# A change to a kernel

A Trainium2 kernel in Tile. Each change is traced through the code before it is run; then its result is given, and at the end why.

## The inputs

From the reference program:

~~~python
D_MODEL = 1024
BATCH = 1
SEQ = 512
DEPTH = 2
HEAD_DIM = 64
RET_HEADS = 8
DIL_HEADS = 8
SB_HEADS = D_MODEL // HEAD_DIM
RET_WIDTH = RET_HEADS * HEAD_DIM
DIL_WIDTH = DIL_HEADS * HEAD_DIM
SB_WIDTH = SB_HEADS * HEAD_DIM
HYB_IN = 4 * RET_WIDTH + 3 * DIL_WIDTH
D_FF = 2816
BLOCK = 128
RET_CHUNK = 128
RET_ROPE_THETA = 10000.0
ROPE_THETA = 500000.0
ROPE_DIM = HEAD_DIM // 4
DILATED_PATTERNS = ((128, 1), (512, 4), (2048, 16))
NORM_EPS = 1e-6
GN_EPS = 1e-5
N_EVEN = (DEPTH + 1) // 2
N_ODD = DEPTH // 2
kernel_name = "hybrid_retention_dilated_stickbreaking_macaron"
_drawn_inputs = setup_inputs
def setup_inputs(seed: int = 0) -> dict:
    key = jax.random.key(seed)
    ks = jax.random.split(key, 16)
    f32 = jnp.float32
    def gain(k, shape):
        return 1.0 + 0.02 * jax.random.normal(k, shape, f32)
    def dense(k, shape, fan_in):
        return jax.random.normal(k, shape, f32) * (fan_in ** -0.5)
    return {
        'x': jax.random.normal(ks[0], (BATCH, SEQ, D_MODEL), f32),
        'ffn1_norm': gain(ks[1], (DEPTH, D_MODEL)),
        'ffn1_w_in': dense(ks[2], (DEPTH, D_MODEL, 2 * D_FF), D_MODEL),
        'ffn1_w_out': dense(ks[3], (DEPTH, D_FF, D_MODEL), D_FF),
        'mix_norm': gain(ks[4], (DEPTH, D_MODEL)),
        'ffn2_norm': gain(ks[5], (DEPTH, D_MODEL)),
        'ffn2_w_in': dense(ks[6], (DEPTH, D_MODEL, 2 * D_FF), D_MODEL),
        'ffn2_w_out': dense(ks[7], (DEPTH, D_FF, D_MODEL), D_FF),
        'hyb_w_in': dense(ks[8], (N_EVEN, D_MODEL, HYB_IN), D_MODEL),
        'ret_gn': gain(ks[9], (N_EVEN, RET_WIDTH)),
        'hyb_w_out': dense(ks[10], (N_EVEN, RET_WIDTH + DIL_WIDTH, D_MODEL), RET_WIDTH + DIL_WIDTH),
        'sb_w_in': dense(ks[11], (N_ODD, D_MODEL, 3 * SB_WIDTH), D_MODEL),
        'sb_w_out': dense(ks[12], (N_ODD, SB_WIDTH, D_MODEL), SB_WIDTH),
        'final_norm': gain(ks[13], (D_MODEL,)),
    }
def setup_inputs(seed=0):
    import zlib
    import numpy as np
    out = dict(_drawn_inputs(seed))
    spreads = {}
    factors = {'ffn1_norm': 4.032, 'ffn2_norm': 5.363, 'ret_gn': 25.967, 'final_norm': 7.548}
    for name, (base, spread) in spreads.items():
        noise = np.random.default_rng([zlib.crc32(name.encode()), seed]).standard_normal(out[name].shape)
        drawn = base * np.exp(spread * noise) if base else spread * noise
        out[name] = __import__('jax').numpy.asarray(drawn.astype(out[name].dtype))
    for name, factor in factors.items():
        out[name] = (out[name] * factor).astype(out[name].dtype)
    return out
~~~

## The kernel

This version passes the check below.

~~~python
from contextlib import ExitStack
import numpy as np
import concourse.bass as bass
import concourse.tile as tile
from concourse import mybir
from concourse._compat import with_exitstack
F32 = mybir.dt.float32
F32R = mybir.dt.float32r
AF = mybir.ActivationFunctionType
ALU = mybir.AluOpType
P = 128
SEQ = 512
D = 1024
DFF = 2816
KC = D // P
FC = DFF // P
NB = SEQ // P
DH = 64
NEG = -1.0e30
NORM_EPS = 1e-6
GN_EPS = 1e-5
@with_exitstack
def trunk(ctx: ExitStack, tc: tile.TileContext, a: dict, out: bass.AP):
    nc = tc.nc
    cpool = ctx.enter_context(tc.tile_pool(name="cpool", bufs=1))
    wraw = ctx.enter_context(tc.tile_pool(name="wraw", bufs=3))
    whi = ctx.enter_context(tc.tile_pool(name="whi", bufs=3))
    wlo = ctx.enter_context(tc.tile_pool(name="wlo", bufs=3))
    hpool = ctx.enter_context(tc.tile_pool(name="hpool", bufs=1))
    big = ctx.enter_context(tc.tile_pool(name="big", bufs=22))
    tmp = ctx.enter_context(tc.tile_pool(name="tmp", bufs=12))
    psa = ctx.enter_context(tc.tile_pool(name="psa", bufs=4, space=bass.MemoryType.PSUM))
    pst = ctx.enter_context(tc.tile_pool(name="pst", bufs=4, space=bass.MemoryType.PSUM))
    count = [0]
    def nm(s):
        count[0] += 1
        return f"{s}_{count[0]}"
    def T(shape=(P, SEQ), dt=F32):
        return tmp.tile(list(shape), dt, tag="tmp", name=nm("tmp"))
    def B(shape, dt):
        return big.tile(list(shape), dt, tag="big", name=nm("big"))
    def ACC():
        return psa.tile([P, SEQ], F32, tag="acc", name=nm("acc"))
    def ATT():
        return pst.tile([P, SEQ], F32, tag="att", name=nm("att"))
    def f32(ap):
        return ap.bitcast(F32)
    act = {"set": None, "load": None, "used": []}
    nosync = mybir.DependencyInfo(mybir.DependencyClass.NoSync, mybir.DependencyReason.DATA)
    def act_set(name):
        if act["set"] == name:
            return
        ld = nc.scalar.preload_act_table_set(name)
        for i in act["used"]:
            tc.add_manual_dep(ld.ins, i.name, nosync, reason="table set order")
        act.update(set=name, load=ld.ins, used=[])
    def func(o, i, f, **kw):
        r = nc.scalar.activation(out=o, in_=i, func=f, **kw)
        tc.add_manual_dep(r.ins, act["load"].name, nosync, reason="table set order")
        act["used"].append(r.ins)
        return r
    LNEXP = "natural_log_exp_and_others"
    SILU = "silu_and_others"
    def const(name, cols, dt=F32):
        t = cpool.tile([P, cols], F32, tag=name, name=name)
        nc.sync.dma_start(t, a[name])
        return t
    def const_r(name, cols):
        t = cpool.tile([P, cols], F32R, tag=name, name=name)
        raw = T((P, cols))
        nc.sync.dma_start(raw, a[name])
        nc.vector.tensor_copy(t, raw)
        return t
    gains = const("gains", 60)
    x = []
    for c in range(KC):
        t = hpool.tile([P, SEQ], F32, tag=f"x{c}", name=f"x{c}")
        nc.sync.dma_start(t, a["xT"][c])
        x.append(t)
    ones_ms = const("ones_ms", P)
    bd = const("bd", P)
    ident = const("ident", P)
    ident_r = const_r("ident", P) if False else None
    eps_n = cpool.tile([P, 1], F32, tag="eps_n", name="eps_n")
    nc.vector.memset(eps_n, NORM_EPS)
    eps_g = cpool.tile([P, 1], F32, tag="eps_g", name="eps_g")
    nc.vector.memset(eps_g, GN_EPS)
    one = cpool.tile([P, 1], F32, tag="one", name="one")
    nc.vector.memset(one, 1.0)
    lo_turn = [0]
    def weight(src, cols):
        raw = wraw.tile([P, 1024], F32, tag="wraw", name=nm("wraw"))
        hi = whi.tile([P, 1024], F32R, tag="whi", name=nm("whi"))
        lo = wlo.tile([P, 1024], F32R, tag="wlo", name=nm("wlo"))
        nc.sync.dma_start(raw[:, :cols], src)
        nc.scalar.copy(out=hi[:, :cols], in_=raw[:, :cols])
        nc.gpsimd.tensor_tensor(out=lo[:, :cols], in0=raw[:, :cols], in1=f32(hi[:, :cols]), op=ALU.subtract)
        return hi, lo
    def mm3(ps, whl, col, rhs_hi, rhs_lo, first, last):
        h, l = whl
        nc.tensor.matmul(ps, h[:, col:col + P], rhs_hi, start=first, stop=False)
        nc.tensor.matmul(ps, h[:, col:col + P], rhs_lo, start=False, stop=False)
        nc.tensor.matmul(ps, l[:, col:col + P], rhs_hi, start=False, stop=last)
    def split(hi, lo, src):
        nc.scalar.copy(out=hi, in_=src)
        nc.vector.tensor_tensor(out=lo, in0=src, in1=f32(hi), op=ALU.subtract)
    hh = [hpool.tile([P, 2, SEQ], F32R, tag=f"h{c}", name=f"h{c}") for c in range(KC)]
    def rstd(ps, eps, eps_t):
        act_set(LNEXP)
        l = T()
        func(l, ps, AF.Ln, bias=eps_t)
        r0 = T()
        func(r0, l, AF.Exp, scale=-0.5)
        b = T()
        nc.vector.scalar_tensor_tensor(out=b, in0=ps, scalar=eps, in1=r0, op0=ALU.add, op1=ALU.mult)
        nc.vector.scalar_tensor_tensor(out=b, in0=b, scalar=-0.5, in1=r0, op0=ALU.mult, op1=ALU.mult)
        r = T()
        nc.vector.scalar_tensor_tensor(out=r, in0=b, scalar=1.5, in1=r0, op0=ALU.add, op1=ALU.mult)
        return r
    def norm_chunk(c, gcol, ss, want_h=True):
        g = gains[:, gcol + c:gcol + c + 1]
        if want_h:
            hi, lo = hh[c][:, 0, :], hh[c][:, 1, :]
            nc.scalar.activation(out=hi, in_=x[c], func=AF.Copy, scale=g)
            nc.vector.scalar_tensor_tensor(out=lo, in0=x[c], scalar=g, in1=f32(hi), op0=ALU.mult, op1=ALU.subtract)
        if c == 0:
            nc.scalar.activation(out=ss, in_=x[c], func=AF.Square)
        else:
            s = T()
            nc.scalar.activation(out=s, in_=x[c], func=AF.Square)
            nc.vector.tensor_add(out=ss, in0=ss, in1=s)
    def norm_r(ss):
        ps = ATT()
        nc.tensor.matmul(ps, ones_ms, ss, start=True, stop=True)
        return rstd(ps, NORM_EPS, eps_n)
    def norm_start():
        return hpool.tile([P, SEQ], F32, tag="ss", name=nm("ss"))
    rt = [hpool.tile([P, SEQ], F32, tag=f"r{i}", name=f"r{i}") for i in range(1)]
    def proj_tile(src, ps):
        w = weight(src, D)
        for k in range(KC):
            mm3(ps, w, k * P, hh[k][:, 0, :], hh[k][:, 1, :], k == 0, k == KC - 1)
    def out_proj(wsrc, n, chunks, scale, gcol, want_h=True):
        ss = norm_start()
        pieces = []
        left, at = n, 0
        while left:
            m = min(left, 8 if left % 7 or left > 14 else 7)
            pieces.append((at, m))
            at, left = at + m, left - m
        for d in range(KC):
            ps = ACC()
            for p0, m in pieces:
                w = weight(wsrc[d][:, p0 * P:(p0 + m) * P], m * P)
                for j in range(m):
                    f = p0 + j
                    mm3(ps, w, j * P, chunks[f][:, 0, :], chunks[f][:, 1, :], f == 0, f == n - 1)
            nc.vector.scalar_tensor_tensor(out=x[d], in0=ps, scalar=scale, in1=x[d], op0=ALU.mult, op1=ALU.add)
            norm_chunk(d, gcol, ss, want_h)
        return ss
    def ffn(ss, w_in, w_out, gcol_next, want_h=True):
        r = norm_r(ss)
        act_set(SILU)
        us = []
        for f in range(FC):
            pg, pu = ACC(), ACC()
            proj_tile(w_in[f], pg)
            t1 = T()
            nc.vector.tensor_mul(out=t1, in0=pg, in1=r)
            s = T()
            func(s, t1, AF.Silu)
            proj_tile(w_in[FC + f], pu)
            t2 = T()
            nc.vector.tensor_mul(out=t2, in0=pu, in1=r)
            nc.vector.tensor_mul(out=t2, in0=t2, in1=s)
            u = B((P, 2, SEQ), F32R)
            split(u[:, 0, :], u[:, 1, :], t2)
            us.append(u)
        return out_proj(w_out, FC, us, 0.5, gcol_next, want_h)
    def token_r(r):
        pt = ATT()
        for t in range(NB):
            nc.tensor.transpose(pt[:, t * P:(t + 1) * P], r[:, t * P:(t + 1) * P], ident)
        rtm = T((P, NB))
        nc.vector.tensor_copy(rtm, pt.rearrange("p (b c) -> p b c", c=P)[:, :, 0])
        return rtm
    def values(wsrc, rtm):
        pv = [ACC() for _ in range(NB)]
        for u in range(4):
            h, l = weight(wsrc[u], 1024)
            for kk in range(2):
                k = 2 * u + kk
                wh, wl = h[:, kk * 512:kk * 512 + 512], l[:, kk * 512:kk * 512 + 512]
                for t in range(NB):
                    hi, lo = hh[k][:, 0, t * P:(t + 1) * P], hh[k][:, 1, t * P:(t + 1) * P]
                    nc.tensor.matmul(pv[t], hi, wh, start=k == 0, stop=False)
                    nc.tensor.matmul(pv[t], hi, wl, start=False, stop=False)
                    nc.tensor.matmul(pv[t], lo, wh, start=False, stop=k == KC - 1)
        vs = []
        for t in range(NB):
            v = B((P, 8, 2, DH), F32R)
            src = pv[t].rearrange("p (h d) -> p h d", d=DH)
            rc = rtm[:, t:t + 1]
            nc.scalar.activation(out=v[:, :, 0, :], in_=src, func=AF.Copy, scale=rc)
            nc.vector.scalar_tensor_tensor(out=v[:, :, 1, :], in0=src, scalar=rc, in1=f32(v[:, :, 0, :]),
                                           op0=ALU.mult, op1=ALU.subtract)
            vs.append(v)
        return vs
    def qk3(ps, st, st_sl, mv, mv_sl, base, last=True):
        rows = slice(base, base + DH)
        nc.tensor.matmul(ps, st[rows, 0, st_sl], mv[rows, 0, mv_sl], start=True, stop=False)
        nc.tensor.matmul(ps, st[rows, 0, st_sl], mv[rows, 1, mv_sl], start=False, stop=False)
        nc.tensor.matmul(ps, st[rows, 1, st_sl], mv[rows, 0, mv_sl], start=False, stop=last)
    def pv_mm(po, v, hd, j, ahl, n, first, last):
        st = v[:, hd, :, :].rearrange("p a d -> p (a d)")
        nc.tensor.matmul(po[:, SEQ - n:], st, ahl[:, 0, :n], start=first, stop=False, skip_group_check=True)
        nc.tensor.matmul(po[:, SEQ - n:], st, ahl[:, 1, :n], start=False, stop=last, skip_group_check=True)
    def fold(o, po, base):
        t = T()
        oth = DH - base
        nc.scalar.copy(out=t[base:base + DH, :], in_=po[oth:oth + DH, :])
        nc.vector.tensor_add(out=o[base:base + DH, :], in0=po[base:base + DH, :], in1=t[base:base + DH, :])
    def qk_plain(src, rr):
        ps = ACC()
        proj_tile(src, ps)
        y = T()
        nc.vector.tensor_mul(out=y, in0=ps, in1=rr)
        q = B((P, 2, SEQ), F32R)
        split(q[:, 0, :], q[:, 1, :], y)
        return q
    def qk_rot(src, cs, mask):
        ps = ACC()
        proj_tile(src, ps)
        sh = T()
        nc.vector.stream_shuffle(sh, ps, mask)
        t1 = T()
        nc.vector.tensor_mul(out=t1, in0=ps, in1=cs[:, 0, :])
        nc.gpsimd.tensor_tensor(out=sh, in0=sh, in1=cs[:, 1, :], op=ALU.mult)
        nc.vector.tensor_add(out=t1, in0=t1, in1=sh)
        q = B((P, 2, SEQ), F32R)
        split(q[:, 0, :], q[:, 1, :], t1)
        return q
    def rot_tables(name, r):
        cs = B((P, 2, SEQ), F32)
        nc.sync.dma_start(cs.rearrange("p a t -> p (a t)"), a[name])
        for i in range(2):
            nc.gpsimd.tensor_tensor(out=cs[:, i, :], in0=cs[:, i, :], in1=r, op=ALU.mult)
        return cs
    def hybrid(ss, gcol_next):
        r = norm_r(ss)
        rtm = token_r(r)
        act_set(SILU)
        gates = []
        for p in range(4):
            ps = ACC()
            proj_tile(a["hyb_g"][p], ps)
            g = T()
            nc.vector.tensor_mul(out=g, in0=ps, in1=r)
            if p % 2 == 0:
                gg = B((P, 2, SEQ), F32)
            gates.append(gg[:, p % 2, :])
            func(gates[-1], g, AF.Silu)
        act_set(LNEXP)
        rv = values(a["hyb_rv"], rtm)
        rot_r = rot_tables("rot_ret", r)
        sw_r = [(i + 16) % 32 for i in range(32)]
        rot_d = rot_tables("rot_dil", r)
        sw_d = [i + 8 if i < 8 else i - 8 if i < 16 else i for i in range(32)]
        outs = []
        for p in range(4):
            q = qk_rot(a["hyb_rq"][p], rot_r, sw_r)
            k = qk_rot(a["hyb_rk"][p], rot_r, sw_r)
            dec = B((P, 2, SEQ), F32)
            nc.sync.dma_start(dec.rearrange("p a t -> p (a t)"), a["decay"][p])
            o = T()
            for e in range(2):
                po = ATT()
                for j in range(NB):
                    n = SEQ - j * P
                    ps = ATT()
                    qk3(ps[:, :n], k, slice(j * P, j * P + P), q, slice(j * P, SEQ), e * DH)
                    t = T()
                    nc.vector.tensor_mul(out=t[:, :n], in0=ps[:, :n], in1=dec[:, e, :n])
                    ah = B((P, 2, SEQ), F32R)
                    split(ah[:, 0, :n], ah[:, 1, :n], t[:, :n])
                    pv_mm(po, rv[j], 2 * p + e, j, ah, n, j == 0, j == NB - 1)
                fold(o, po, e * DH)
            mu = ATT()
            nc.tensor.matmul(mu, bd, o, start=True, stop=True)
            nc.vector.tensor_sub(out=o, in0=o, in1=mu)
            sq = T()
            nc.scalar.activation(out=sq, in_=o, func=AF.Square)
            var = ATT()
            nc.tensor.matmul(var, bd, sq, start=True, stop=True)
            rs = rstd(var, GN_EPS, eps_g)
            nc.vector.scalar_tensor_tensor(out=rs, in0=rs, scalar=gains[:, 56 + p:57 + p], in1=gates[p],
                                           op0=ALU.mult, op1=ALU.mult)
            nc.vector.tensor_mul(out=o, in0=o, in1=rs)
            oo = B((P, 2, SEQ), F32R)
            split(oo[:, 0, :], oo[:, 1, :], o)
            outs.append(oo)
        dv = values(a["hyb_dv"], rtm)
        dmask = B((P, SEQ), F32)
        nc.sync.dma_start(dmask, a["dmask"])
        for p in range(4):
            q = qk_rot(a["hyb_dq"][p], rot_d, sw_d)
            k = qk_rot(a["hyb_dk"][p], rot_d, sw_d)
            o = T()
            for e in range(2):
                pt = []
                pns = []
                for i in range(NB):
                    n = (i + 1) * P
                    ps = ATT()
                    qk3(ps[:, :n], q, slice(i * P, n), k, slice(0, n), e * DH)
                    s = T()
                    m = T((P, 1))
                    nc.vector.scalar_tensor_tensor(out=s[:, :n], in0=ps[:, :n], scalar=0.125,
                                                   in1=dmask[:, SEQ - n:], op0=ALU.mult, op1=ALU.add)
                    nc.vector.tensor_reduce(out=m, in_=s[:, :n], axis=mybir.AxisListType.X, op=ALU.max,
                                            negate=True)
                    den = T((P, 1))
                    func(s[:, :n], s[:, :n], AF.Exp, bias=m, accum_out=den)
                    rd = T((P, 1))
                    nc.vector.reciprocal(rd, den)
                    nc.gpsimd.tensor_scalar(s[:, :n], s[:, :n], rd, None, op0=ALU.mult)
                    pns.append(s)
                po = ATT()
                for j in range(NB):
                    n = SEQ - j * P
                    pt = ATT()
                    for i in range(j, NB):
                        nc.tensor.transpose(pt[:, (i - j) * P:(i - j + 1) * P], pns[i][:, j * P:j * P + P], ident)
                    ah = B((P, 2, SEQ), F32R)
                    split(ah[:, 0, :n], ah[:, 1, :n], pt[:, :n])
                    pv_mm(po, dv[j], 2 * p + e, j, ah, n, j == 0, j == NB - 1)
                fold(o, po, e * DH)
            oo = B((P, 2, SEQ), F32R)
            split(oo[:, 0, :], oo[:, 1, :], o)
            outs.append(oo)
        return out_proj(a["hyb_o"], 8, outs, 1.0, gcol_next)
    tri = const_r("tri", P)
    nones = const_r("nones", P)
    idr = const_r("ident", P) if False else cpool.tile([P, P], F32R, tag="idr", name="idr")
    nc.vector.tensor_copy(idr, ident)
    cmask = const_r("cmask", P)
    def stick(ss, gcol_next):
        r = norm_r(ss)
        rtm = token_r(r)
        r8 = hpool.tile([P, SEQ], F32, tag="r8", name="r8")
        nc.scalar.mul(out=r8, in_=r, mul=0.125)
        act_set(LNEXP)
        vs = [values(a["sb_v"][g], rtm) for g in range(2)]
        outs = []
        for p in range(8):
            q = qk_plain(a["sb_q"][p], r8)
            k = qk_plain(a["sb_k"][p], r)
            o = T()
            for e in range(2):
                sps = {}
                zs = {}
                po = ACC()
                for j in reversed(range(NB)):
                    n = SEQ - j * P
                    z = ATT()
                    zs[j] = z
                    qk3(z[:, :n], k, slice(j * P, j * P + P), q, slice(j * P, SEQ), e * DH, last=False)
                    nc.tensor.matmul(z[:, :P], idr, cmask, start=False, stop=True)
                    t = T()
                    nc.scalar.activation(out=t[:, :n], in_=z[:, :n], func=AF.Abs)
                    func(t[:, :n], t[:, :n], AF.Exp, scale=-1.0)
                    func(t[:, :n], t[:, :n], AF.Ln, bias=one)
                    nc.vector.scalar_tensor_tensor(out=t[:, :n], in0=z[:, :n], scalar=0.0, in1=t[:, :n],
                                                   op0=ALU.max, op1=ALU.add)
                    sp = B((P, 2, SEQ), F32R)
                    split(sp[:, 0, :n], sp[:, 1, :n], t[:, :n])
                    sps[j] = sp
                    for jj in range(NB - 1, j, -1):
                        m = SEQ - jj * P
                        for c in range(2):
                            nc.tensor.matmul(z[:, n - m:n], nones, sps[jj][:, c, :m], start=False, stop=False,
                                             skip_group_check=True)
                    for c in range(2):
                        nc.tensor.matmul(z[:, :n], tri, sp[:, c, :n], start=False, stop=c == 1,
                                         skip_group_check=True)
                    w = T()
                    func(w[:, :n], z[:, :n], AF.Exp)
                    ah = B((P, 2, SEQ), F32R)
                    split(ah[:, 0, :n], ah[:, 1, :n], w[:, :n])
                    sps[("a", j)] = ah
                for j in range(NB):
                    pv_mm(po, vs[p // 4][j], (2 * p + e) % 8, j, sps[("a", j)], SEQ - j * P, j == 0, j == NB - 1)
                fold(o, po, e * DH)
            oo = B((P, 2, SEQ), F32R)
            split(oo[:, 0, :], oo[:, 1, :], o)
            outs.append(oo)
        return out_proj(a["sb_o"], 8, outs, 1.0, gcol_next)
    ss = norm_start()
    for c in range(KC):
        norm_chunk(c, 0, ss)
    for l in range(2):
        ss = ffn(ss, a["f1_in"][l], a["f1_out"][l], 24 * l + 8)
        ss = (hybrid if l == 0 else stick)(ss, 24 * l + 16)
        ss = ffn(ss, a["f2_in"][l], a["f2_out"][l], 24 * (l + 1), want_h=l == 0)
    r = norm_r(ss)
    for c in range(KC):
        y = T()
        nc.vector.scalar_tensor_tensor(out=y, in0=x[c], scalar=gains[:, 48 + c:49 + c], in1=r,
                                       op0=ALU.mult, op1=ALU.mult)
        nc.sync.dma_start(out[c], y)
def _constants():
    f = np.float32
    i = np.arange(P)
    c = {}
    c["ones_ms"] = np.full((P, P), 1.0 / D, f)
    c["bd"] = ((i[:, None] // DH == i[None, :] // DH) / DH).astype(f)
    c["ident"] = np.eye(P, dtype=f)
    c["tri"] = np.where(i[:, None] >= i[None, :], f(-1), f(0)).astype(f)
    c["nones"] = np.full((P, P), -1, f)
    c["cmask"] = np.where(i[:, None] < i[None, :], f(0), f(NEG)).astype(f)
    t = np.arange(SEQ, dtype=f)
    def angles(half, theta):
        inv = f(1.0) / (f(theta) ** (np.arange(half, dtype=f) / f(half)))
        return t[None, :] * inv[:, None].astype(f)
    ang = angles(32, 10000.0)
    cos, sin = np.cos(ang), np.sin(ang)
    rows_c, rows_s = np.zeros((P, SEQ), f), np.zeros((P, SEQ), f)
    for p in range(P):
        g, j = (p % DH) // 32, p % 32
        rows_c[p] = cos[g * 16 + j % 16]
        rows_s[p] = sin[g * 16 + j % 16] * (-1 if j < 16 else 1)
    c["rot_ret"] = np.concatenate([rows_c, rows_s], 1)
    ang = angles(8, 500000.0)
    cos, sin = np.cos(ang), np.sin(ang)
    rows_c, rows_s = np.ones((P, SEQ), f), np.zeros((P, SEQ), f)
    for p in range(P):
        j = p % DH
        if j < 16:
            rows_c[p] = cos[j % 8]
            rows_s[p] = sin[j % 8] * (-1 if j < 8 else 1)
    c["rot_dil"] = np.concatenate([rows_c, rows_s], 1)
    d = np.arange(SEQ)[None, :] - i[:, None]
    dec = np.zeros((8, P, SEQ), np.float64)
    for h in range(8):
        lg = np.log1p(-(2.0 ** (-5.0 - h)))
        dec[h] = np.where(d >= 0, np.exp(np.maximum(d, 0) * lg) * DH ** -0.5, 0.0)
    c["decay"] = dec.reshape(4, 2, P, SEQ).transpose(0, 2, 1, 3).reshape(4, P, 2 * SEQ).astype(f)
    dist = i[:, None] + (SEQ - P) - np.arange(SEQ)[None, :]
    mult = ((dist <= 128).astype(int) + (dist % 4 == 0) * (dist <= 512) + (dist % 16 == 0) * (dist <= 2048)) * (dist >= 0)
    c["dmask"] = np.where(mult > 0, np.log(np.maximum(mult, 1)), NEG).astype(f)
    return {k: np.ascontiguousarray(v, dtype=f) for k, v in c.items()}
def _layout(i):
    def g(n):
        return np.asarray(i[n])
    def cols(w):
        n = w.shape[-1] // P
        return np.ascontiguousarray(w.reshape(KC, P, n, P).transpose(2, 1, 0, 3).reshape(n, P, D))
    def rows(w):
        n = w.shape[0] // P
        return np.ascontiguousarray(w.reshape(n, P, KC, P).transpose(2, 1, 0, 3).reshape(KC, P, n * P))
    def vals(w):
        return np.ascontiguousarray(w.reshape(4, 2, P, 512).transpose(0, 2, 1, 3).reshape(4, P, 1024))
    o = {"xT": np.ascontiguousarray(g("x")[0].T.reshape(KC, P, SEQ))}
    for n, s in (("f1", "ffn1"), ("f2", "ffn2")):
        w = g(s + "_w_in")
        o[n + "_in"] = np.stack([cols(w[l]) for l in range(2)])
        w = g(s + "_w_out")
        o[n + "_out"] = np.stack([rows(w[l]) for l in range(2)])
    w = g("hyb_w_in")[0]
    e = np.arange(DH)
    half = np.where(e % 32 < 16, (e // 32) * 16 + e % 32, 32 + (e // 32) * 16 + e % 32 - 16)
    perm = (np.arange(8)[:, None] * DH + half[None, :]).reshape(-1)
    o["hyb_rq"] = cols(w[:, :512][:, perm])
    o["hyb_rk"] = cols(w[:, 512:1024][:, perm])
    o["hyb_rv"] = vals(w[:, 1024:1536])
    o["hyb_g"] = cols(w[:, 1536:2048])
    o["hyb_dq"] = cols(w[:, 2048:2560])
    o["hyb_dk"] = cols(w[:, 2560:3072])
    o["hyb_dv"] = vals(w[:, 3072:3584])
    o["hyb_o"] = rows(g("hyb_w_out")[0])
    w = g("sb_w_in")[0]
    o["sb_q"] = cols(w[:, :1024])
    o["sb_k"] = cols(w[:, 1024:2048])
    o["sb_v"] = np.stack([vals(w[:, 2048:2560]), vals(w[:, 2560:])])
    o["sb_o"] = rows(g("sb_w_out")[0])
    def gc(v):
        return v.reshape(-1, P).T
    f1, mx, f2 = g("ffn1_norm"), g("mix_norm"), g("ffn2_norm")
    parts = []
    for l in range(2):
        parts += [gc(f1[l]), gc(mx[l]), gc(f2[l])]
    parts += [gc(g("final_norm")), gc(g("ret_gn")[0])]
    o["gains"] = np.ascontiguousarray(np.concatenate(parts, 1))
    return o
def kernel(**inputs):
    import concourse.bacc as _bacc
    from concourse.bass_utils import run_bass_kernel_spmd as _run
    arrays = {**_layout(inputs), **_constants()}
    nc = _bacc.Bacc("TRN2", target_bir_lowering=False, num_devices=1)
    args = {
        n: nc.dram_tensor(n, v.shape, mybir.dt.from_np(v.dtype), kind="ExternalInput").ap()
        for n, v in arrays.items()
    }
    out = nc.dram_tensor("outT", (KC, P, SEQ), F32, kind="ExternalOutput").ap()
    with tile.TileContext(nc) as tc:
        trunk(tc, args, out)
    r = _run(nc, [arrays], core_ids=[0])
    got = r.results[0]["outT"]
    return np.ascontiguousarray(got.reshape(D, SEQ).T)[None]
~~~

## The check

Each version is built for the chip and then run in the instruction-level simulator with its race detector on. The run must end, and the outputs must be finite and agree with the reference within bounds. A version can fail by a data race, a semaphore race, a deadlock, NaN or inf, wrong values, a read of memory that it has not written, or a refusal by the build. The simulator fills memory that was never written with NaN and refuses most reads of bytes that still belong to an earlier tile. Tile gives a tile its slot at its first write; tiles of one tag take their slots in the order in which the code first writes them, while other ready work may be reordered; a deadlock over slots is found when the kernel is built.

## Change 1, to the kernel above

~~~diff
--- before.py
+++ after.py
@@ -29,8 +29,8 @@
     hpool = ctx.enter_context(tc.tile_pool(name="hpool", bufs=1))
     big = ctx.enter_context(tc.tile_pool(name="big", bufs=22))
     tmp = ctx.enter_context(tc.tile_pool(name="tmp", bufs=12))
-    psa = ctx.enter_context(tc.tile_pool(name="psa", bufs=4, space=bass.MemoryType.PSUM))
-    pst = ctx.enter_context(tc.tile_pool(name="pst", bufs=4, space=bass.MemoryType.PSUM))
+    psa = ctx.enter_context(tc.tile_pool(name="psa", bufs=3, space=bass.MemoryType.PSUM))
+    pst = ctx.enter_context(tc.tile_pool(name="pst", bufs=5, space=bass.MemoryType.PSUM))
     count = [0]
     def nm(s):
         count[0] += 1
@@ -80,7 +80,6 @@
     ones_ms = const("ones_ms", P)
     bd = const("bd", P)
     ident = const("ident", P)
-    ident_r = const_r("ident", P) if False else None
     eps_n = cpool.tile([P, 1], F32, tag="eps_n", name="eps_n")
     nc.vector.memset(eps_n, NORM_EPS)
     eps_g = cpool.tile([P, 1], F32, tag="eps_g", name="eps_g")
@@ -103,6 +102,9 @@
         nc.tensor.matmul(ps, l[:, col:col + P], rhs_hi, start=False, stop=last)
     def split(hi, lo, src):
         nc.scalar.copy(out=hi, in_=src)
+        nc.vector.tensor_tensor(out=lo, in0=src, in1=f32(hi), op=ALU.subtract)
+    def split_pool(hi, lo, src):
+        nc.gpsimd.tensor_copy(out=hi, in_=src)
         nc.vector.tensor_tensor(out=lo, in0=src, in1=f32(hi), op=ALU.subtract)
     hh = [hpool.tile([P, 2, SEQ], F32R, tag=f"h{c}", name=f"h{c}") for c in range(KC)]
     def rstd(ps, eps, eps_t):
@@ -135,7 +137,6 @@
         return rstd(ps, NORM_EPS, eps_n)
     def norm_start():
         return hpool.tile([P, SEQ], F32, tag="ss", name=nm("ss"))
-    rt = [hpool.tile([P, SEQ], F32, tag=f"r{i}", name=f"r{i}") for i in range(1)]
     def proj_tile(src, ps):
         w = weight(src, D)
         for k in range(KC):
@@ -181,54 +182,69 @@
         pt = ATT()
         for t in range(NB):
             nc.tensor.transpose(pt[:, t * P:(t + 1) * P], r[:, t * P:(t + 1) * P], ident)
-        rtm = T((P, NB))
+        rtm = cpool.tile([P, NB], F32, tag="rtm", name=nm("rtm"))
         nc.vector.tensor_copy(rtm, pt.rearrange("p (b c) -> p b c", c=P)[:, :, 0])
         return rtm
     def values(wsrc, rtm):
-        pv = [ACC() for _ in range(NB)]
-        for u in range(4):
+        pv = [ACC(), ACC()]
+        for u in range(2):
             h, l = weight(wsrc[u], 1024)
-            for kk in range(2):
-                k = 2 * u + kk
-                wh, wl = h[:, kk * 512:kk * 512 + 512], l[:, kk * 512:kk * 512 + 512]
+            for kk in range(4):
+                k = 4 * u + kk
+                wh, wl = h[:, kk * 256:kk * 256 + 256], l[:, kk * 256:kk * 256 + 256]
                 for t in range(NB):
                     hi, lo = hh[k][:, 0, t * P:(t + 1) * P], hh[k][:, 1, t * P:(t + 1) * P]
-                    nc.tensor.matmul(pv[t], hi, wh, start=k == 0, stop=False)
-                    nc.tensor.matmul(pv[t], hi, wl, start=False, stop=False)
-                    nc.tensor.matmul(pv[t], lo, wh, start=False, stop=k == KC - 1)
+                    o = pv[t // 2][:, (t % 2) * 256:(t % 2) * 256 + 256]
+                    nc.tensor.matmul(o, hi, wh, start=k == 0 and t % 2 == 0, stop=False, skip_group_check=True)
+                    nc.tensor.matmul(o, hi, wl, start=False, stop=False, skip_group_check=True)
+                    nc.tensor.matmul(o, lo, wh, start=False, stop=k == KC - 1, skip_group_check=True)
         vs = []
         for t in range(NB):
-            v = B((P, 8, 2, DH), F32R)
-            src = pv[t].rearrange("p (h d) -> p h d", d=DH)
+            if t % 2 == 0:
+                vv = B((P, 2, 4, 2, DH), F32R)
+            v = vv[:, t % 2]
+            src = pv[t // 2][:, (t % 2) * 256:(t % 2) * 256 + 256].rearrange("p (h d) -> p h d", d=DH)
             rc = rtm[:, t:t + 1]
             nc.scalar.activation(out=v[:, :, 0, :], in_=src, func=AF.Copy, scale=rc)
             nc.vector.scalar_tensor_tensor(out=v[:, :, 1, :], in0=src, scalar=rc, in1=f32(v[:, :, 0, :]),
                                            op0=ALU.mult, op1=ALU.subtract)
             vs.append(v)
         return vs
-    def qk3(ps, st, st_sl, mv, mv_sl, base, last=True):
+    BANKS = ("B0", "C0", "A0", "B1", "C1", "A1")
+    PARTS = {"A0": [(0, 0, 0)], "A1": [(1, 0, 0)], "B0": [(0, 1, 0), (0, 3, 384)], "B1": [(1, 1, 0), (1, 3, 384)],
+             "C0": [(0, 2, 0)], "C1": [(1, 2, 0)]}
+    WIDTH = {b: 256 if b[0] == "C" else SEQ for b in BANKS}
+    WHERE = {(e, j): (b, at) for b, ps in PARTS.items() for e, j, at in ps}
+    def size(j):
+        return SEQ - j * P
+    def qk3(ps, st, st_sl, mv, mv_sl, base, first=True, last=True):
         rows = slice(base, base + DH)
-        nc.tensor.matmul(ps, st[rows, 0, st_sl], mv[rows, 0, mv_sl], start=True, stop=False)
-        nc.tensor.matmul(ps, st[rows, 0, st_sl], mv[rows, 1, mv_sl], start=False, stop=False)
-        nc.tensor.matmul(ps, st[rows, 1, st_sl], mv[rows, 0, mv_sl], start=False, stop=last)
-    def pv_mm(po, v, hd, j, ahl, n, first, last):
-        st = v[:, hd, :, :].rearrange("p a d -> p (a d)")
-        nc.tensor.matmul(po[:, SEQ - n:], st, ahl[:, 0, :n], start=first, stop=False, skip_group_check=True)
-        nc.tensor.matmul(po[:, SEQ - n:], st, ahl[:, 1, :n], start=False, stop=last, skip_group_check=True)
-    def fold(o, po, base):
-        t = T()
-        oth = DH - base
-        nc.scalar.copy(out=t[base:base + DH, :], in_=po[oth:oth + DH, :])
-        nc.vector.tensor_add(out=o[base:base + DH, :], in0=po[base:base + DH, :], in1=t[base:base + DH, :])
+        nc.tensor.matmul(ps, st[rows, 0, st_sl], mv[rows, 0, mv_sl], start=first, stop=False, skip_group_check=True)
+        nc.tensor.matmul(ps, st[rows, 0, st_sl], mv[rows, 1, mv_sl], start=False, stop=False, skip_group_check=True)
+        nc.tensor.matmul(ps, st[rows, 1, st_sl], mv[rows, 0, mv_sl], start=False, stop=last, skip_group_check=True)
+    def attend(v, p, banks, o):
+        for e in range(2):
+            po = ACC()
+            for j in range(NB):
+                b, at = WHERE[e, j]
+                n = size(j)
+                st = v[j][:, 2 * (p % 2) + e, :, :].rearrange("p a d -> p (a d)")
+                for c in range(2):
+                    nc.tensor.matmul(po[:, SEQ - n:], st, banks[b][:, c, at:at + n], start=j == 0 and c == 0,
+                                     stop=j == NB - 1 and c == 1, skip_group_check=True)
+            t = T()
+            rows, oth = slice(e * DH, e * DH + DH), slice(DH - e * DH, 2 * DH - e * DH)
+            nc.scalar.copy(out=t[rows, :], in_=po[oth, :])
+            nc.vector.tensor_add(out=o[rows, :], in0=po[rows, :], in1=t[rows, :])
     def qk_plain(src, rr):
         ps = ACC()
         proj_tile(src, ps)
         y = T()
         nc.vector.tensor_mul(out=y, in0=ps, in1=rr)
         q = B((P, 2, SEQ), F32R)
-        split(q[:, 0, :], q[:, 1, :], y)
+        split_pool(q[:, 0, :], q[:, 1, :], y)
         return q
-    def qk_rot(src, cs, mask):
+    def qk_rot(src, cs, mask, scale=1.0):
         ps = ACC()
         proj_tile(src, ps)
         sh = T()
@@ -236,9 +252,11 @@
         t1 = T()
         nc.vector.tensor_mul(out=t1, in0=ps, in1=cs[:, 0, :])
         nc.gpsimd.tensor_tensor(out=sh, in0=sh, in1=cs[:, 1, :], op=ALU.mult)
-        nc.vector.tensor_add(out=t1, in0=t1, in1=sh)
+        nc.gpsimd.tensor_tensor(out=t1, in0=t1, in1=sh, op=ALU.add)
         q = B((P, 2, SEQ), F32R)
-        split(q[:, 0, :], q[:, 1, :], t1)
+        nc.scalar.activation(out=q[:, 0, :], in_=t1, func=AF.Copy, scale=scale)
+        nc.vector.scalar_tensor_tensor(out=q[:, 1, :], in0=t1, scalar=scale, in1=f32(q[:, 0, :]),
+                                       op0=ALU.mult, op1=ALU.subtract)
         return q
     def rot_tables(name, r):
         cs = B((P, 2, SEQ), F32)
@@ -246,6 +264,76 @@
         for i in range(2):
             nc.gpsimd.tensor_tensor(out=cs[:, i, :], in0=cs[:, i, :], in1=r, op=ALU.mult)
         return cs
+    sw_r = [(i + 16) % 32 for i in range(32)]
+    sw_d = [i + 8 if i < 8 else i - 8 if i < 16 else i for i in range(32)]
+    def retention_core(p, q, k, v, gate, outs):
+        dec = B((P, 2, SEQ), F32)
+        nc.sync.dma_start(dec.rearrange("p a t -> p (a t)"), a["decay"][p])
+        banks = {}
+        for b in BANKS:
+            ps = ATT()
+            for i, (e, j, at) in enumerate(PARTS[b]):
+                n = size(j)
+                qk3(ps[:, at:at + n], k, slice(j * P, j * P + P), q, slice(j * P, SEQ), e * DH)
+            t = T()
+            for e, j, at in PARTS[b]:
+                n = size(j)
+                nc.vector.tensor_mul(out=t[:, at:at + n], in0=ps[:, at:at + n], in1=dec[:, e, :n])
+            banks[b] = B((P, 2, SEQ), F32R)
+            w = WIDTH[b]
+            split(banks[b][:, 0, :w], banks[b][:, 1, :w], t[:, :w])
+        o = T()
+        attend(v, p, banks, o)
+        mu = ATT()
+        nc.tensor.matmul(mu, bd, o, start=True, stop=True)
+        nc.vector.tensor_sub(out=o, in0=o, in1=mu)
+        sq = T()
+        nc.scalar.activation(out=sq, in_=o, func=AF.Square)
+        var = ATT()
+        nc.tensor.matmul(var, bd, sq, start=True, stop=True)
+        rs = rstd(var, GN_EPS, eps_g)
+        nc.vector.scalar_tensor_tensor(out=rs, in0=rs, scalar=gains[:, 56 + p:57 + p], in1=gate,
+                                       op0=ALU.mult, op1=ALU.mult)
+        nc.vector.tensor_mul(out=o, in0=o, in1=rs)
+        oo = B((P, 2, SEQ), F32R)
+        split_pool(oo[:, 0, :], oo[:, 1, :], o)
+        outs.append(oo)
+    QPARTS = {"A0": [(0, 3, 0)], "A1": [(1, 3, 0)], "B0": [(0, 2, 0), (0, 0, 384)], "B1": [(1, 2, 0), (1, 0, 384)],
+              "C0": [(0, 1, 0)], "C1": [(1, 1, 0)]}
+    def dilated_core(p, q, k, v, dmask, outs):
+        rows = {}
+        for b in BANKS:
+            ps = ATT()
+            s = T()
+            for e, i, at in QPARTS[b]:
+                n = (i + 1) * P
+                qk3(ps[:, at:at + n], q, slice(i * P, n), k, slice(0, n), e * DH)
+            for e, i, at in QPARTS[b]:
+                n = (i + 1) * P
+                sl = slice(at, at + n)
+                st = T((P, 4))
+                nc.vector.tensor_tensor(out=s[:, sl], in0=ps[:, sl], in1=dmask[:, SEQ - n:], op=ALU.add)
+                nc.vector.tensor_reduce(out=st[:, 0:1], in_=s[:, sl], axis=mybir.AxisListType.X, op=ALU.max,
+                                        negate=True)
+                func(s[:, sl], s[:, sl], AF.Exp, bias=st[:, 0:1], accum_out=st[:, 1:2])
+                nc.vector.reciprocal(st[:, 2:3], st[:, 1:2])
+                nc.gpsimd.tensor_scalar(s[:, sl], s[:, sl], st[:, 2:3], None, op0=ALU.mult)
+                rows[e, i] = s[:, sl]
+        banks = {}
+        for b in BANKS:
+            pt = ATT()
+            for e, j, at in PARTS[b]:
+                for i in range(j, NB):
+                    nc.tensor.transpose(pt[:, at + (i - j) * P:at + (i - j + 1) * P], rows[e, i][:, j * P:j * P + P],
+                                        ident)
+            banks[b] = B((P, 2, SEQ), F32R)
+            w = WIDTH[b]
+            split(banks[b][:, 0, :w], banks[b][:, 1, :w], pt[:, :w])
+        o = T()
+        attend(v, p, banks, o)
+        oo = B((P, 2, SEQ), F32R)
+        split_pool(oo[:, 0, :], oo[:, 1, :], o)
+        outs.append(oo)
     def hybrid(ss, gcol_next):
         r = norm_r(ss)
         rtm = token_r(r)
@@ -261,139 +349,92 @@
             gates.append(gg[:, p % 2, :])
             func(gates[-1], g, AF.Silu)
         act_set(LNEXP)
-        rv = values(a["hyb_rv"], rtm)
         rot_r = rot_tables("rot_ret", r)
-        sw_r = [(i + 16) % 32 for i in range(32)]
         rot_d = rot_tables("rot_dil", r)
-        sw_d = [i + 8 if i < 8 else i - 8 if i < 16 else i for i in range(32)]
         outs = []
-        for p in range(4):
-            q = qk_rot(a["hyb_rq"][p], rot_r, sw_r)
-            k = qk_rot(a["hyb_rk"][p], rot_r, sw_r)
-            dec = B((P, 2, SEQ), F32)
-            nc.sync.dma_start(dec.rearrange("p a t -> p (a t)"), a["decay"][p])
-            o = T()
-            for e in range(2):
-                po = ATT()
-                for j in range(NB):
-                    n = SEQ - j * P
-                    ps = ATT()
-                    qk3(ps[:, :n], k, slice(j * P, j * P + P), q, slice(j * P, SEQ), e * DH)
-                    t = T()
-                    nc.vector.tensor_mul(out=t[:, :n], in0=ps[:, :n], in1=dec[:, e, :n])
-                    ah = B((P, 2, SEQ), F32R)
-                    split(ah[:, 0, :n], ah[:, 1, :n], t[:, :n])
-                    pv_mm(po, rv[j], 2 * p + e, j, ah, n, j == 0, j == NB - 1)
-                fold(o, po, e * DH)
-            mu = ATT()
-            nc.tensor.matmul(mu, bd, o, start=True, stop=True)
-            nc.vector.tensor_sub(out=o, in0=o, in1=mu)
-            sq = T()
-            nc.scalar.activation(out=sq, in_=o, func=AF.Square)
-            var = ATT()
-            nc.tensor.matmul(var, bd, sq, start=True, stop=True)
-            rs = rstd(var, GN_EPS, eps_g)
-            nc.vector.scalar_tensor_tensor(out=rs, in0=rs, scalar=gains[:, 56 + p:57 + p], in1=gates[p],
-                                           op0=ALU.mult, op1=ALU.mult)
-            nc.vector.tensor_mul(out=o, in0=o, in1=rs)
-            oo = B((P, 2, SEQ), F32R)
-            split(oo[:, 0, :], oo[:, 1, :], o)
-            outs.append(oo)
-        dv = values(a["hyb_dv"], rtm)
-        dmask = B((P, SEQ), F32)
-        nc.sync.dma_start(dmask, a["dmask"])
-        for p in range(4):
-            q = qk_rot(a["hyb_dq"][p], rot_d, sw_d)
-            k = qk_rot(a["hyb_dk"][p], rot_d, sw_d)
-            o = T()
-            for e in range(2):
-                pt = []
-                pns = []
-                for i in range(NB):
-                    n = (i + 1) * P
-                    ps = ATT()
-                    qk3(ps[:, :n], q, slice(i * P, n), k, slice(0, n), e * DH)
-                    s = T()
-                    m = T((P, 1))
-                    nc.vector.scalar_tensor_tensor(out=s[:, :n], in0=ps[:, :n], scalar=0.125,
-                                                   in1=dmask[:, SEQ - n:], op0=ALU.mult, op1=ALU.add)
-                    nc.vector.tensor_reduce(out=m, in_=s[:, :n], axis=mybir.AxisListType.X, op=ALU.max,
-                                            negate=True)
-                    den = T((P, 1))
-                    func(s[:, :n], s[:, :n], AF.Exp, bias=m, accum_out=den)
-                    rd = T((P, 1))
-                    nc.vector.reciprocal(rd, den)
-                    nc.gpsimd.tensor_scalar(s[:, :n], s[:, :n], rd, None, op0=ALU.mult)
-                    pns.append(s)
-                po = ATT()
-                for j in range(NB):
-                    n = SEQ - j * P
-                    pt = ATT()
-                    for i in range(j, NB):
-                        nc.tensor.transpose(pt[:, (i - j) * P:(i - j + 1) * P], pns[i][:, j * P:j * P + P], ident)
-                    ah = B((P, 2, SEQ), F32R)
-                    split(ah[:, 0, :n], ah[:, 1, :n], pt[:, :n])
-                    pv_mm(po, dv[j], 2 * p + e, j, ah, n, j == 0, j == NB - 1)
-                fold(o, po, e * DH)
-            oo = B((P, 2, SEQ), F32R)
-            split(oo[:, 0, :], oo[:, 1, :], o)
-            outs.append(oo)
+        vs = {}
+        def prep(i):
+            p = i % 4
+            if i < 4:
+                if p % 2 == 0:
+                    vs[i // 2] = values(a["hyb_rv"][p // 2], rtm)
+                return (qk_rot(a["hyb_rq"][p], rot_r, sw_r), qk_rot(a["hyb_rk"][p], rot_r, sw_r))
+            if p % 2 == 0:
+                vs[i // 2] = values(a["hyb_dv"][p // 2], rtm)
+            return (qk_rot(a["hyb_dq"][p], rot_d, sw_d, 0.125), qk_rot(a["hyb_dk"][p], rot_d, sw_d))
+        for i in range(8):
+            if i == 3:
+                dmask = B((P, SEQ), F32)
+                nc.sync.dma_start(dmask, a["dmask"])
+            q, k = prep(i)
+            if i < 4:
+                retention_core(i, q, k, vs[i // 2], gates[i], outs)
+            else:
+                dilated_core(i - 4, q, k, vs[i // 2], dmask, outs)
         return out_proj(a["hyb_o"], 8, outs, 1.0, gcol_next)
     tri = const_r("tri", P)
     nones = const_r("nones", P)
-    idr = const_r("ident", P) if False else cpool.tile([P, P], F32R, tag="idr", name="idr")
+    idr = cpool.tile([P, P], F32R, tag="idr", name="idr")
     nc.vector.tensor_copy(idr, ident)
-    cmask = const_r("cmask", P)
+    def stick_core(p, q, k, v, cm, outs):
+        banks = {}
+        for e in range(2):
+            zs, sps = {}, {}
+            for b in BANKS[3 * e:3 * e + 3]:
+                wd = WIDTH[b]
+                z = zs[b] = ATT()
+                w0, wn = {"A": (5, 3), "B": (0, 4), "C": (5, 2)}[b[0]]
+                nc.tensor.matmul(z[:, :wn * P], idr, cm[:, w0 * P:(w0 + wn) * P], start=True, stop=False,
+                                 skip_group_check=True)
+                for _, j, at in PARTS[b]:
+                    n = size(j)
+                    qk3(z[:, at:at + n], k, slice(j * P, j * P + P), q, slice(j * P, SEQ), e * DH, first=False)
+                zw = z[:, :wd]
+                t = T()[:, :wd]
+                nc.scalar.activation(out=t, in_=zw, func=AF.Abs)
+                func(t, t, AF.Exp, scale=-1.0)
+                func(t, t, AF.Ln, bias=one)
+                nc.vector.scalar_tensor_tensor(out=t, in0=zw, scalar=0.0, in1=t, op0=ALU.max, op1=ALU.add)
+                sps[b] = B((P, 2, SEQ), F32R)
+                split_pool(sps[b][:, 0, :wd], sps[b][:, 1, :wd], t)
+            for b in BANKS[3 * e:3 * e + 3]:
+                wd = WIDTH[b]
+                z = zs[b]
+                for _, j, at in PARTS[b]:
+                    n = size(j)
+                    for jj in range(NB - 1, j - 1, -1):
+                        m = size(jj)
+                        sb, sat = WHERE[e, jj]
+                        for c in range(2):
+                            nc.tensor.matmul(z[:, at + n - m:at + n], tri if jj == j else nones,
+                                             sps[sb][:, c, sat:sat + m], start=False, stop=jj == j and c == 1,
+                                             skip_group_check=True)
+                w = T()[:, :wd]
+                func(w, z[:, :wd], AF.Exp)
+                banks[b] = B((P, 2, SEQ), F32R)
+                split_pool(banks[b][:, 0, :wd], banks[b][:, 1, :wd], w)
+        o = T()
+        attend(v, p, banks, o)
+        oo = B((P, 2, SEQ), F32R)
+        split_pool(oo[:, 0, :], oo[:, 1, :], o)
+        outs.append(oo)
     def stick(ss, gcol_next):
         r = norm_r(ss)
         rtm = token_r(r)
         r8 = hpool.tile([P, SEQ], F32, tag="r8", name="r8")
         nc.scalar.mul(out=r8, in_=r, mul=0.125)
         act_set(LNEXP)
-        vs = [values(a["sb_v"][g], rtm) for g in range(2)]
+        cm = B((P, 1024), F32R)
+        raw = B((P, 1024), F32)
+        nc.sync.dma_start(raw, a["cmask"])
+        nc.vector.tensor_copy(cm, raw)
         outs = []
         for p in range(8):
+            if p % 2 == 0:
+                v = values(a["sb_v"][p // 2], rtm)
             q = qk_plain(a["sb_q"][p], r8)
             k = qk_plain(a["sb_k"][p], r)
-            o = T()
-            for e in range(2):
-                sps = {}
-                zs = {}
-                po = ACC()
-                for j in reversed(range(NB)):
-                    n = SEQ - j * P
-                    z = ATT()
-                    zs[j] = z
-                    qk3(z[:, :n], k, slice(j * P, j * P + P), q, slice(j * P, SEQ), e * DH, last=False)
-                    nc.tensor.matmul(z[:, :P], idr, cmask, start=False, stop=True)
-                    t = T()
-                    nc.scalar.activation(out=t[:, :n], in_=z[:, :n], func=AF.Abs)
-                    func(t[:, :n], t[:, :n], AF.Exp, scale=-1.0)
-                    func(t[:, :n], t[:, :n], AF.Ln, bias=one)
-                    nc.vector.scalar_tensor_tensor(out=t[:, :n], in0=z[:, :n], scalar=0.0, in1=t[:, :n],
-                                                   op0=ALU.max, op1=ALU.add)
-                    sp = B((P, 2, SEQ), F32R)
-                    split(sp[:, 0, :n], sp[:, 1, :n], t[:, :n])
-                    sps[j] = sp
-                    for jj in range(NB - 1, j, -1):
-                        m = SEQ - jj * P
-                        for c in range(2):
-                            nc.tensor.matmul(z[:, n - m:n], nones, sps[jj][:, c, :m], start=False, stop=False,
-                                             skip_group_check=True)
-                    for c in range(2):
-                        nc.tensor.matmul(z[:, :n], tri, sp[:, c, :n], start=False, stop=c == 1,
-                                         skip_group_check=True)
-                    w = T()
-                    func(w[:, :n], z[:, :n], AF.Exp)
-                    ah = B((P, 2, SEQ), F32R)
-                    split(ah[:, 0, :n], ah[:, 1, :n], w[:, :n])
-                    sps[("a", j)] = ah
-                for j in range(NB):
-                    pv_mm(po, vs[p // 4][j], (2 * p + e) % 8, j, sps[("a", j)], SEQ - j * P, j == 0, j == NB - 1)
-                fold(o, po, e * DH)
-            oo = B((P, 2, SEQ), F32R)
-            split(oo[:, 0, :], oo[:, 1, :], o)
-            outs.append(oo)
+            stick_core(p, q, k, v, cm, outs)
         return out_proj(a["sb_o"], 8, outs, 1.0, gcol_next)
     ss = norm_start()
     for c in range(KC):
@@ -417,7 +458,9 @@
     c["ident"] = np.eye(P, dtype=f)
     c["tri"] = np.where(i[:, None] >= i[None, :], f(-1), f(0)).astype(f)
     c["nones"] = np.full((P, P), -1, f)
-    c["cmask"] = np.where(i[:, None] < i[None, :], f(0), f(NEG)).astype(f)
+    cm = np.zeros((P, 8, P), f)
+    cm[:, [0, 3, 5]] = np.where(i[:, None] < i[None, :], f(0), f(NEG))[:, None, :]
+    c["cmask"] = cm.reshape(P, 8 * P)
     t = np.arange(SEQ, dtype=f)
     def angles(half, theta):
         inv = f(1.0) / (f(theta) ** (np.arange(half, dtype=f) / f(half)))
@@ -459,7 +502,8 @@
         n = w.shape[0] // P
         return np.ascontiguousarray(w.reshape(n, P, KC, P).transpose(2, 1, 0, 3).reshape(KC, P, n * P))
     def vals(w):
-        return np.ascontiguousarray(w.reshape(4, 2, P, 512).transpose(0, 2, 1, 3).reshape(4, P, 1024))
+        n = w.shape[1] // 256
+        return np.ascontiguousarray(w.reshape(2, 4, P, n, 256).transpose(3, 0, 2, 1, 4).reshape(n, 2, P, 1024))
     o = {"xT": np.ascontiguousarray(g("x")[0].T.reshape(KC, P, SEQ))}
     for n, s in (("f1", "ffn1"), ("f2", "ffn2")):
         w = g(s + "_w_in")
@@ -481,7 +525,7 @@
     w = g("sb_w_in")[0]
     o["sb_q"] = cols(w[:, :1024])
     o["sb_k"] = cols(w[:, 1024:2048])
-    o["sb_v"] = np.stack([vals(w[:, 2048:2560]), vals(w[:, 2560:])])
+    o["sb_v"] = vals(w[:, 2048:])
     o["sb_o"] = rows(g("sb_w_out")[0])
     def gc(v):
         return v.reshape(-1, P).T
~~~

### Trace

1. Hunks in order.
   - Pools: `psa` 4 to 3 and `pst` 4 to 5. The unused `ident_r` and `rt` go.
   - `split_pool` is added. `rtm` moves to `cpool`, tag `rtm`.
   - `values` now handles 256 columns per call in two ACC banks, with `vv` in `big`.
   - `BANKS`, `PARTS`, `WIDTH` and `WHERE` pack several key blocks in one bank. `qk3` gains `first` and skips the group check. `attend` replaces `pv_mm` and `fold`.
   - `qk_rot` gains `scale` and a Pool add.
   - `retention_core`, `dilated_core` and `stick_core` are new, with `prep` and the loop over eight.
   - `cmask` becomes [128, 1024], and `vals` and `sb_v` are laid out anew.

2. Space. PSUM is 3 + 5 = 8 banks, the whole memory. In SBUF, `big` still has 22 slots of 4 KiB: `vv` is 2·4·2·64·4 = 4096 bytes, and `cm` and `raw` are 4096 each. `cpool` loses `cmask` (512 bytes) and gains 16 bytes for `rtm`. No growth.

3. ACC slots. `values` holds two, `ffn` holds `pg` and `pu`, and `attend` and `qk_*` hold one at a time. Three suffice. ATT: `stick_core` holds three `z` for one e, and the next e needs three more out of five. Each `z` of e=0 is freed by its last `func(w, z[:, :wd], AF.Exp)`, whose inputs were all first written earlier. No cycle there.

4. `big` slots. Retention at i=3: one `gg`, two rotation tables, three `outs`, two `vv`, q, k, `dec`, `dmask`, six banks = 18, plus `oo` = 19. Dilated at i=7: seven `outs`, two `vv`, `dmask`, q, k, six banks, `oo` = 19. Stick at p=7: `cm` 1, v 2, q and k 2, outs 7, banks 6, sps of e=1 3 = 21, and `oo` makes 22 even if no `sps` of e=1 is released. This just fits, and `raw` was released long before.

5. `tmp` slots. Dilated holds six `s` in `rows`, and each `st` dies at its `tensor_scalar`; two are live per B bank. That is about eight of 12. In stick `r` stays live with `t`, `w` and `o`. `rtm` in a one-slot tag is allocated in `hybrid` and again in `stick`; its first readers are all before hybrid's `out_proj`, so the second write can follow.

6. Layout of values. `reshape(2, 4, P, n, 256).transpose(3, 0, 2, 1, 4)` puts input row (4u+kk)·128+p at [g][u][p, kk·256+c]. The kernel uses `k = 4 * u + kk` and `kk * 256`. For p=5 in stick, group 2 holds heads 8 to 11 and `2 * (p % 2) + e` gives 2 or 3, so heads 10 and 11. Correct. Hybrid `vs[i // 2]` is set at i = 0, 2, 4, 6 with groups 0, 1, 0, 1.

7. Does packing two token blocks in one bank lose sums? First trip k=0, t=0: start is True, clearing the bank's bits and writing columns 0-255. At t=1 start is False; the bits in 256-511 are clear, so the matmul overwrites. t=2 and t=3 do likewise in the second bank. At k=4 and k=7 all adds. The Trainium skill's PSUM page gives this as one of the two valid idioms: first_mm only on the first matmul, with disjoint columns.

8. Retention `qk3` in B0: part (0,1,0) writes columns 0-383 with start on its first matmul, and part (0,3,384) then starts again at 384-511. The second start clears bits, not data, and the first group's three matmuls are already traced before it. Could the second group's start slip ahead of the first group's third matmul, which waits for the low half of k? That would make the third overwrite. The tool's description says two TensorE instructions on one bank keep queue order, and the PSUM page says matmuls complete in issue order. The hazard closes on that order. It is the thinnest spot. Dilated B banks (384 + 128) have the same shape.

9. Row tiles: in one bank both parts have the same e, so the same 64 rows; stick adds full 128-row matmuls, which use every row group. The `ATT` tiles of e=0 and e=1 differ. No two disjoint row tiles write one `ATT` tile.

10. Retention values: B tile `t` gets 0-383 and 384-511 before `split` over 512; C gets 256 and WIDTH is 256; A gets 512. Nothing unwritten is read. `dec[:, e, :n]` is indexed as before.

11. Dilated. `rows[0, 2]` is s[:, 0:384] and `rows[0, 0]` is s[:, 384:512]. For `PARTS["B0"]`, j=1 takes i=1..3 at 0, 128, 256 and j=3 takes i=3 at 384. C takes i=2, 3 for j=2. A takes i=0..3. All slices satisfy j ≤ i. The 0.125 now sits in q: `hi` is rounded 0.125·t1 and `lo` is the remainder of the same product, a power of two, so no loss. `dmask` is then only added.

12. Stick mask. A uses cm blocks 5-7: diagonal, zero, zero, over columns 0-383. Columns 384-511 are not covered, but the start cleared their bits, so the first `qk3` matmul with `first=False` overwrites there and later ones add. B uses blocks 0-3 with masks at 0 and 3, matching diagonals of j=1 at 0 and j=3 at 384. C uses 5 and 6, matching width 256. Masked entries give Abs 1e30, Exp 0, Ln 0 and max 0: finite.

13. Second stick phase. For j=1 in B, jj=3 goes to `z[:, 256:384]` from `sps["B0"]` 384-511, jj=2 to 128-383 from C, and jj=1 to 0-383 with `tri`. For j=3 only `tri` at 384-511. For j=0, jj=1 reads B 0-383 into 128-511. All use start False on set bits, after the ACT and DVE reads of `z`, an overlap that is tracked. Right sums.

14. `attend`: the first matmul covers all 512 columns at j=0, c=0; later j add on the tail. For e=1, rows are 64-127 and oth 0-63, as `fold` had.

15. Pool operands. `split_pool` sources are `y`, `o`, `t` and `w`, all in `tmp`; `t1` and `sh` likewise. None is PSUM. The source `pt` and the retention `t` still use the ScalarE copy. Pool writing F32R already occurs for `lo`; the Trainium skill does not say how a Pool copy rounds to float32r, so a small precision risk stays open.

16. New names: `tri`, `nones`, `idr` are bound before `stick_core` is called. `cm` is written by `tensor_copy` from `raw`, whose DMA reads [128, 1024], the new shape of `cmask`.

17. Weighing: no fault followed through. The riskiest new access is the second start in the B banks, closed by the PE queue order on a bank and by each group being complete when the next is issued. The rounding of the Pool copy is next. The forecast is that the version passes.

Verdict before the run: it passes the check (chance of passing: 83 in 100).

### Result

The version passed the check.

## Why change 1 passed

A near version failed with a data race:

~~~text
PsumBankConflict: PSUM bank conflict (core 0): PE WRITE(att_430_2888) and the earlier PE WRITE(att_430_2888) both use PSUM bank 3, partitions 0-31, and nothing orders them: the earlier instruction is PE instruction #1845 and engine PE is only synchronized with PE instructions through #1830. PSUM collision: two Tensor Engine matmuls from different row tiles (stationary operands at SBUF partitions 0 and 64, tiling mode 64x128) write the same PSUM bank quadrant (partitions 0-127 and 0-127) without ordering. The PE array runs different row tiles of one tiling mode concurrently; on trn2 this is NRT error 1004 (PSUM_COLLISION) at 4 or more fp32 columns per matmul and silently wrong sums at 1-2 col [cut]
~~~

From that version to this one (the hunks that bear on the fault; 2 others are left out):

~~~diff
--- before.py
+++ after.py
@@ -196,5 +196,5 @@
                     hi, lo = hh[k][:, 0, t * P:(t + 1) * P], hh[k][:, 1, t * P:(t + 1) * P]
                     o = pv[t // 2][:, (t % 2) * 256:(t % 2) * 256 + 256]
-                    nc.tensor.matmul(o, hi, wh, start=k == 0, stop=False, skip_group_check=True)
+                    nc.tensor.matmul(o, hi, wh, start=k == 0 and t % 2 == 0, stop=False, skip_group_check=True)
                     nc.tensor.matmul(o, hi, wl, start=False, stop=False, skip_group_check=True)
                     nc.tensor.matmul(o, lo, wh, start=False, stop=k == KC - 1, skip_group_check=True)
@@ -211,7 +211,8 @@
             vs.append(v)
         return vs
-    BANKS = ("B0", "B1", "C", "A0", "A1")
+    BANKS = ("B0", "C0", "A0", "B1", "C1", "A1")
     PARTS = {"A0": [(0, 0, 0)], "A1": [(1, 0, 0)], "B0": [(0, 1, 0), (0, 3, 384)], "B1": [(1, 1, 0), (1, 3, 384)],
-             "C": [(0, 2, 0), (1, 2, 256)]}
+             "C0": [(0, 2, 0)], "C1": [(1, 2, 0)]}
+    WIDTH = {b: 256 if b[0] == "C" else SEQ for b in BANKS}
     WHERE = {(e, j): (b, at) for b, ps in PARTS.items() for e, j, at in ps}
     def size(j):
@@ -298,5 +300,5 @@
         outs.append(oo)
     QPARTS = {"A0": [(0, 3, 0)], "A1": [(1, 3, 0)], "B0": [(0, 2, 0), (0, 0, 384)], "B1": [(1, 2, 0), (1, 0, 384)],
-              "C": [(0, 1, 0), (1, 1, 256)]}
+              "C0": [(0, 1, 0)], "C1": [(1, 1, 0)]}
     def dilated_core(p, q, k, v, dmask, outs):
         rows = {}
@@ -375,34 +378,40 @@
     nc.vector.tensor_copy(idr, ident)
     def stick_core(p, q, k, v, cm, outs):
-        zs, sps, banks = {}, {}, {}
-        for b in BANKS:
-            z = zs[b] = ATT()
-            w0, wn = {"A": (5, 3), "B": (0, 4), "C": (3, 4)}[b[0]]
-            nc.tensor.matmul(z[:, :wn * P], idr, cm[:, w0 * P:(w0 + wn) * P], start=True, stop=False,
-                             skip_group_check=True)
-            for e, j, at in PARTS[b]:
-                n = size(j)
-                qk3(z[:, at:at + n], k, slice(j * P, j * P + P), q, slice(j * P, SEQ), e * DH, first=False)
-            t = T()
-            nc.scalar.activation(out=t, in_=z, func=AF.Abs)
-            func(t, t, AF.Exp, scale=-1.0)
-            func(t, t, AF.Ln, bias=one)
-            nc.vector.scalar_tensor_tensor(out=t, in0=z, scalar=0.0, in1=t, op0=ALU.max, op1=ALU.add)
-            sps[b] = B((P, 2, SEQ), F32R)
-            split_pool(sps[b][:, 0, :], sps[b][:, 1, :], t)
-        for b in BANKS:
-            z = zs[b]
-            for e, j, at in PARTS[b]:
-                n = size(j)
-                for jj in range(NB - 1, j - 1, -1):
-                    m = size(jj)
-                    sb, sat = WHERE[e, jj]
-                    for c in range(2):
-                        nc.tensor.matmul(z[:, at + n - m:at + n], tri if jj == j else nones, sps[sb][:, c, sat:sat + m],
-                                         start=False, stop=jj == j and c == 1, skip_group_check=True)
-            w = T()
-            func(w, z, AF.Exp)
-            banks[b] = B((P, 2, SEQ), F32R)
-            split_pool(banks[b][:, 0, :], banks[b][:, 1, :], w)
+        banks = {}
+        for e in range(2):
+            zs, sps = {}, {}
+            for b in BANKS[3 * e:3 * e + 3]:
+                wd = WIDTH[b]
+                z = zs[b] = ATT()
+                w0, wn = {"A": (5, 3), "B": (0, 4), "C": (5, 2)}[b[0]]
+                nc.tensor.matmul(z[:, :wn * P], idr, cm[:, w0 * P:(w0 + wn) * P], start=True, stop=False,
+                                 skip_group_check=True)
+                for _, j, at in PARTS[b]:
+                    n = size(j)
+                    qk3(z[:, at:at + n], k, slice(j * P, j * P + P), q, slice(j * P, SEQ), e * DH, first=False)
+                zw = z[:, :wd]
+                t = T()[:, :wd]
+                nc.scalar.activation(out=t, in_=zw, func=AF.Abs)
+                func(t, t, AF.Exp, scale=-1.0)
+                func(t, t, AF.Ln, bias=one)
+                nc.vector.scalar_tensor_tensor(out=t, in0=zw, scalar=0.0, in1=t, op0=ALU.max, op1=ALU.add)
+                sps[b] = B((P, 2, SEQ), F32R)
+                split_pool(sps[b][:, 0, :wd], sps[b][:, 1, :wd], t)
+            for b in BANKS[3 * e:3 * e + 3]:
+                wd = WIDTH[b]
+                z = zs[b]
+                for _, j, at in PARTS[b]:
+                    n = size(j)
+                    for jj in range(NB - 1, j - 1, -1):
+                        m = size(jj)
+                        sb, sat = WHERE[e, jj]
+                        for c in range(2):
+                            nc.tensor.matmul(z[:, at + n - m:at + n], tri if jj == j else nones,
+                                             sps[sb][:, c, sat:sat + m], start=False, stop=jj == j and c == 1,
+                                             skip_group_check=True)
+                w = T()[:, :wd]
+                func(w, z[:, :wd], AF.Exp)
+                banks[b] = B((P, 2, SEQ), F32R)
+                split_pool(banks[b][:, 0, :wd], banks[b][:, 1, :wd], w)
         o = T()
         attend(v, p, banks, o)
~~~

The place most easily broken is which head half shares an `ATT` bank. `qk3` takes `rows = slice(base, base + DH)` with base `e * DH`, so its stationary operand starts at partition 0 for e=0 and 64 for e=1.

In the passing version each entry of `PARTS` and `QPARTS` carries one e: `"C0": [(0, 2, 0)], "C1": [(1, 2, 0)]`. The B entries pair two blocks of the same e. The matmuls in `stick_core` whose stationary operand is `idr`, `tri` or `nones` take 128 rows and so span both halves.

The near version had `"C": [(0, 2, 0), (1, 2, 256)]` and `"C": [(0, 1, 0), (1, 1, 256)]`, so 64-row matmuls from both halves wrote one bank. Its message says this: operands at partitions 0 and 64, mode 64x128, one bank quadrant, nothing ordering them. The exact pair is likely in a C bank; the message gives no source line. Disjoint columns do not help. The message states the rule, and the PSUM skill page agrees: different row tiles may not write one bank at the same time, and the chip raises error 1004 or gives wrong sums.

The near version also had `start=k == 0` in `values`. The t=1 start would clear the bits of t=0, whose k=1 matmul would overwrite its sum. `k == 0 and t % 2 == 0` prevents it.

The trace in hindsight. The forecast was right. Step 9 decided it: "in one bank both parts have the same e, so the same 64 rows" is what separates this version from the near one, though step 17 ranked the second start in the B banks as riskier. Step 7 closed the other repaired fault, the bit clearing in `values`. Recounted: 8 banks; 18 then 19 and 19 `big` slots in `hybrid`; 21 then 22 in stick; heads 10 and 11 for p=5. Step 8 rests on queue order, which holds there because both parts use the same rows. The pass settles the Pool-copy rounding of step 15 for the simulator only; for the chip it stays open.

To carry over. When a change packs several small-contraction matmul groups into one PSUM bank quadrant, check that all stationary operands shorter than 128 rows in one tiling mode start at the same partition or that a wait or an explicit drain orders them, and that only the first group in the bank quadrant sets `start` if the groups interleave.
